# A change to a kernel

A Trainium2 kernel in raw Bass. Each change is traced through the code before it is run; then its result is given, and at the end why.

## The inputs

From the reference program:

~~~python
D_MODEL = 1024
BATCH = 1
SEQ = 512
DEPTH = 2
CHUNK = 64
N_MIXERS = 2
RWKV_HEAD = 64
RWKV_HEADS = D_MODEL // RWKV_HEAD
DECAY_LORA = 64
AAA_LORA = 64
MV_LORA = 32
GATE_LORA = 160
GN_EPS = 64e-5
CONV_WIDTH = 31
FFN_CONV_WIDTH = 3
D_FF = 2816
MEM_TOKENS = 256
XATTN_HEADS = 4
XATTN_HEAD_DIM = D_MODEL // XATTN_HEADS
NORM_EPS = 1e-6
LN_EPS = 1e-5
DEPTH_2 = 1
Q_BLOCK = 128
GLA_HEADS = 4
GLA_DK = 64
GLA_DV = 128
GLA_LOWRANK = 16
GLA_TAU = 16.0
FOX_HEADS = 8
FOX_HD = 64
CONV_W = 3
EPS = 1e-6
GLA_WIDTH = GLA_HEADS * GLA_DV
FOX_WIDTH = FOX_HEADS * FOX_HD
IN_SPLITS = (GLA_HEADS * GLA_DK, GLA_HEADS * GLA_DK, GLA_WIDTH, GLA_WIDTH, GLA_LOWRANK,
             FOX_WIDTH, FOX_WIDTH, FOX_WIDTH, FOX_HEADS, D_MODEL, D_MODEL)
IN_COLS = sum(IN_SPLITS)
IN_OFFSETS = tuple(int(v) for v in np.cumsum(IN_SPLITS)[:-1])
_drawn_inputs = setup_inputs
def setup_inputs(seed=0):
    out = dict(first_inputs(seed))
    for name, value in second_inputs(seed + 1).items():
        if name != "x":
            out[name + "_2"] = value
    return out
def setup_inputs(seed=0):
    import zlib
    import numpy as np
    out = dict(_drawn_inputs(seed))
    spreads = {}
    factors = {'mem_norm_g': 4.211,
     'norm_xattn_g': 6.365,
     'rwkv_w1': 2.908,
     'rwkv_w2': 2.832,
     'rwkv_ln_b': 3.326,
     'conv_b_in': 4.234,
     'conv_ln_b': 4.352,
     'conv_b_out': 2.736,
     'norm_mix_g_2': 3.566,
     'gla_alpha_b_2': 3.462,
     'gla_out_norm_g_2': 8.0,
     'fox_q_norm_g_2': 8.0,
     'fox_k_norm_g_2': 8.0,
     'gate_b_2': 3.801,
     'norm_ffn_g_2': 12.033,
     'conv_b_2': 16.646,
     'norm_final_g_2': 7.821}
    for name, (base, spread) in spreads.items():
        noise = np.random.default_rng([zlib.crc32(name.encode()), seed]).standard_normal(out[name].shape)
        drawn = base * np.exp(spread * noise) if base else spread * noise
        out[name] = __import__('jax').numpy.asarray(drawn.astype(out[name].dtype))
    for name, factor in factors.items():
        out[name] = (out[name] * factor).astype(out[name].dtype)
    return out
~~~

## The kernel

This version passes the check below. Parts that the changes do not touch are left out, as marked.

~~~python
from contextlib import ExitStack
import numpy as np
import concourse.bass as bass
from concourse import mybir
F32 = mybir.dt.float32
F32R = mybir.dt.float32r
ALU = mybir.AluOpType
ACT = mybir.ActivationFunctionType
AX = mybir.AxisListType
P = 128
D = 1024
KT = D // P
T = 512
MEM = 256
FF = 2816
FT = FF // P
BLOCKS = 8
SLOTS = 4
CH = 64
# ... lines 20 to 60 left out
def constants():
# ... lines 62 to 68 left out
    core = [(ss // 16 == tt // 16) & (ss < tt),
            (ss // 16 == tt // 16) & (tt < ss),
            (ss // 32 == tt // 32) & (ss // 16 != tt // 16) & (tt < ss),
            (ss // 32 != tt // 32) & (tt < ss),
            ss < tt, ss <= tt, ss == tt]
    scan = np.broadcast_to(f(np.arange(T) % CH != 0)[None, :], (P, T))
    prep = np.zeros((P, 4, 8), np.float32)
    for k in range(4):
        prep[:64, k, 2 * k] = 1
        prep[64:, k, 2 * k + 1] = 1
    bsel = np.zeros((P, 4, P), np.float32)
# ... lines 80 to 85 stand in the diff
    for h in range(8):
        negsel[32 + h, h, :] = -1
    return {
# ... lines 89 to 98 stand in the diff
        self.eng, self.sem, self.base, self.n, self.at = eng, sem, 0, 0, None
    def step(self, ins):
        ins.then_inc(self.sem, 1)
        self.n += 1
    def wait(self, back=0):
        v = self.base + self.n - back
        self.eng.wait_ge(self.sem, v if self.at is None else self.at + v)
    def enter(self, i, stride):
        self.base, self.n, self.at = self.base + self.n, 0, i * stride
    def leave(self, rounds, stride):
        assert self.n == stride, (self.n, stride)
        self.base, self.n, self.at = self.base + stride * rounds, 0, None
# ... lines 111 to 114 left out
        for what, n in counts.items():
# ... lines 116 to 122 left out
def build_program(nc, dram):
# ... lines 124 to 171 left out
    with ctx:
# ... lines 173 to 175 left out
        def at(name, shape, dtype, offset):
            assert offset + size(shape) <= nc.sbuf_usable_end, (name, offset)
            return nc.alloc_sbuf_tensor_at(name, shape, dtype, offset=offset)
# ... lines 179 to 203 left out
        ident, ones, blk64 = (common[:, j * P:(j + 1) * P] for j in range(3))
# ... lines 205 to 213 left out
        seq = {n: seqs[:, j] for j, n in enumerate("wakrv")}
        v_at = cursor[0] - 16384
        yx_at = cursor[0]
# ... lines 217 to 219 left out
        bsel = at("bsel", [P, 4, P], F32, rstd_at)
# ... lines 221 to 232 left out
        def core(name, shape):
            r = next(r for r in room if r[0] + size(shape) <= r[1])
            r[0] += size(shape)
            return at("core_" + name, shape, F32, r[0] - size(shape))
        def both(name, *shape):
            return [core(f"{name}{g}", [P, *shape, CH]) for g in range(2)]
        c_core = place("c_core", [P, 7, CH])
        m_n16, m_a, m_be, ident64 = c_core[:, 0, :], c_core[:, 1:4, :], c_core[:, 4:6, :], c_core[:, 6, :]
# ... lines 241 to 247 stand in the diff
        cursor[0] = zone
        keys = place("keys", [P, KT, MEM])
        vals = place("vals", [P, KT, MEM])
# ... lines 251 to 310 left out
        psum = ctx.enter_context(nc.psum_tensor("psum", [P, 8, T], F32))
        bank = [psum[:, i, :] for i in range(8)]
        raw_in = [sem(f"raw_in{i}") for i in range(SLOTS)]
        x_in = [sem(f"x_in{j}") for j in range(4)]
        par_in, common_in, selk_in, ccore_in, cpost_in, xagain_in = (
            sem(n) for n in ("par_in", "common_in", "selk_in", "ccore_in", "cpost_in", "xagain_in"))
# ... lines 317 to 328 left out
        dve_chain, act_chain = sem("dve_chain"), sem("act_chain")
        bsel_in, kss_ready, rn_ready, bsel_mm, kk_ready = (
            sem(n) for n in ("bsel_in", "kss_ready", "rn_ready", "bsel_mm", "kk_ready"))
# ... lines 332 to 334 left out
        core_in, core_x, core_v, core_a, core_s = ([sem(f"core_{e}{g}") for g in range(2)] for e in ("in", "x", "v", "a", "s"))
# ... lines 336 to 357 left out
        UC = SLOTS
        SC = 2
        def numbered(names, per=1, first=()):
# ... lines 361 to 371 stand in the diff
            if isinstance(i, int):
                return table[what, i + ahead]
            return i * (table[what, 2] - table[what, 1]) + (table[what, 2] - (2 - ahead) * (table[what, 2] - table[what, 1]))
        LOWS_FIRST = (UNIT0["g2"] + 3) // SLOTS
        assert UNIT0["g2"] < LOWS_FIRST * SLOTS <= UNIT0["g2"] + SLOTS
        block = ctx.enter_context(nc.Block())
        @block.sync
        def _(sp):
            for j in range(4):
                sp.dma_start(xt[:, 2 * j:2 * j + 2, 1:T + 1], dram["x"][:, 2 * j:2 * j + 2, :]).then_inc(x_in[j], 16)
            sp.dma_start(common[:, :], dram["c_common"]).then_inc(common_in, 16)
            sp.dma_start(par[:, :], dram["par"]).then_inc(par_in, 16)
            sp.dma_start(selk[:, :, :], dram["c_prep"].rearrange("p (k h) -> p k h", k=4)).then_inc(selk_in, 16)
            sp.dma_start(c_core[:, :, :], dram["c_core"].rearrange("p (k t) -> p k t", t=CH)).then_inc(ccore_in, 16)
            with sp.Fori(0, UNITS // SLOTS) as i:
                for s in range(SLOTS):
                    sp.wait_ge(split_done, i * SLOTS + s + 1)
                    sp.dma_start(raw[:, s, :], dram["weights"][i * SLOTS + s]).then_inc(raw_in[s], 16)
        @block.gpsimd
        def _(pool):
# ... lines 392 to 394 left out
                    pool.tensor_tensor(wl[:, s, :], raw[:, s, :], wh[:, s, :].bitcast(F32),
                                       ALU.subtract).then_inc(split_done, 1)
            def core_stage(i, c, n):
# ... lines 398 to 404 stand in the diff
                        pool.wait_ge(core_x[g], when(X_AT, "N", i, 1))
                        pool.tensor_copy(WA[g][:, :, :, :], seqs[:, 0:2, i + (8 * g + 2), :, :]).then_inc(core_s[g], 1)
                if n:
                    for g in range(2):
                        if c:
                            pool.wait_ge(core_in[g], when(IN_AT, "KM", i, 0))
# ... lines 411 to 430 left out
        def _(pe):
# ... lines 432 to 525 left out
            def key_norms(p):
                pe.wait_ge(rn_ready, 1)
                pe.wait_ge(bsel_in, 16)
# ... lines 529 to 552 left out
            def inside(q, out, lhsT, rhs, start=True, stop=True):
                ins = []
                for h in range(2):
                    p = slice(CH * h, CH * h + CH)
                    ins.append(pe.matmul(out(q)[p, :], lhsT(q)[p, :], rhs(q)[p, :], start=start, stop=stop))
                return ins
            def across(q, out, lhsT, rhs, start=True, stop=True):
                ins = []
                for h in range(2):
                    p, o = slice(CH * h, CH * h + CH), slice(CH * (1 - h), CH * (1 - h) + CH)
                    ins.append(pe.matmul(out(q)[o, :], lhsT(q)[p, :], rhs(q)[p, :], start=start, stop=stop))
                return ins
            def done(sems, g, q, ins):
                if q == 3:
                    for i in ins:
                        i.then_inc(sems[g], 1)
            def slot(g, b, half):
                return lambda q: bank[4 * g + b][:, half * 256 + q * CH:half * 256 + (q + 1) * CH]
# ... lines 571 to 574 left out
            def of(buf, j=None):
                return lambda q: buf[:, q, :] if j is None else buf[:, j, q, :]
# ... lines 577 to 583 left out
            def core_km(g, q):
                inside(q, split_slots(g, 0, 3), of(AK[g], 1), lambda q: WRE[g][:, q, :, :])
                done(core_in, g, q, inside(q, split_slots(g, 3, 4), of(VS[g]), eye))
            def core_m2(g, q):
                inside(q, slot(g, 0, 0), of(AN0[g]), of(ND[g]))
                done(core_in, g, q, inside(q, slot(g, 0, 1), of(ND[g]), of(AN0[g])))
            def core_x_(g, q):
                across(q, slot(g, 2, 0), of(WR[g], 0), of(SS[g]), stop=False)
                done(core_x, g, q, across(q, slot(g, 2, 0), of(BE[g], 0), of(KTV[g], 1), start=False))
            def core_m4(g, q):
                inside(q, slots(g, 0), of(T1M[g], 2), lambda q: T1M[g][:, 0:2, q, :])
                done(core_in, g, q, inside(q, slot(g, 1, 0), of(T1M[g], 1), of(T1M[g], 2)))
            def core_u(g, q):
                done(core_x, g, q, across(q, slot(g, 2, 1), of(TF[g]), of(XX[g])))
            def core_m8(g, q):
# ... lines 599 to 607 stand in the diff
                inside(q, slot(g, 1, 1), of(KTV[g], 0), of(KTV[g], 1), stop=False)
                done(core_in, g, q, inside(q, slot(g, 1, 1), of(AT[g]), of(UU[g]), start=False))
            def core_tt(g, q):
                across(q, slot(g, 1, 0), of(TBZ[g], 0), eye)
                done(core_x, g, q, across(q, slot(g, 1, 1), of(AN[g], 0), of(TBZ[g], 0)))
            def core_t32(g, q):
                done(core_x, g, q, across(q, slot(g, 0, 0), of(TBZ[g], 1), of(TBZ[g], 2)))
                done(core_in, g, q, inside(q, slot(g, 1, 1), of(TBZ[g], 2), of(TBZ[g], 1)))
            def core_z(g, q):
                done(core_x, g, q, across(q, slot(g, 1, 0), of(AN[g], 1), of(TBZ[g], 0)))
            def core_t64(g, q):
                done(core_x, g, q, across(q, slot(g, 1, 1), of(TBZ[g], 1), of(TBZ[g], 2)))
            def held(i):
                if not isinstance(i, int):
# ... lines 622 to 640 stand in the diff
                        held(i)
                    if n:
                        pe.wait_ge(core_a[g], when(ACT_AT, "M2", i, 1))
                        held(i)
                        core_m4(g, 0)
                        core_m4(g, 1)
                    if c:
                        pe.wait_ge(core_a[g], when(ACT_AT, "X", i, 0))
# ... lines 649 to 655 left out
                for g in range(2):
                    if n:
                        pe.wait_ge(core_a[g], when(ACT_AT, "M4", i, 1))
                        pe.wait_ge(core_v[g], when(DVE_AT, "M4", i, 1))
                        held(i)
                    if n > 1:
                        pe.wait_ge(core_s[g], when(POOL_AT, "WA", i, 2))
                        held(i)
                    for q in range(4):
                        if n:
# ... lines 666 to 692 stand in the diff
                    held(i)
# ... lines 694 to 721 stand in the diff
                    core_n(g, q, lambda q: seq["a"][:, 8 * g, q, :], lambda q: seq["w"][:, 8 * g, q, :])
            core_round(-1, 0, 2)
            with pe.Fori(0, NCH - 2) as i:
                core_round(i, 2, 2)
            core_round(NCH - 2, 2, 1)
            core_round(NCH - 1, 2, 0)
            for g in range(2):
                pe.wait_ge(core_v[g], DVE_AT["T64", NCH - 1])
                pe.wait_ge(core_a[g], ACT_AT["Y", NCH - 1])
# ... lines 731 to 740 left out
            pe.wait_ge(cpost_in, 16)
            pe.wait_ge(evacuated, plan("g2", "tile") + 8 + UC)
            for k in range(KT + 2):
                if k < KT:
# ... lines 745 to 751 stand in the diff
                    n = k - 2
                    pe.wait_ge(post_sq, n + 1)
                    if n >= 4:
                        pe.wait_ge(post_ln, n - 3)
                    pe.matmul(bank[2 + n % 4][:, :], blk64, sq[:, n % 2, :], start=True, stop=True).then_inc(var_pe, 1)
# ... lines 757 to 1036 left out
        def _(act):
# ... lines 1038 to 1041 left out
            def weight_high(u, i=None, per=SLOTS):
# ... lines 1043 to 1054 left out
                act.activation(wh[:, s, :], raw[:, s, :], ACT.Identity).then_inc(split_hi, 1)
# ... lines 1056 to 1070 left out
            def mix_part(m):
# ... lines 1072 to 1076 left out
                act.activation(sq[:, m % 2, :], x(k), ACT.Identity, scale=omu[:, c:c + 1]).then_inc(part_ready, 1)
            def mix_high(name, k0, k1):
                to = mixh[MIX_TO[name]]
                for k in range(k0, k1):
                    m = MIXES.index(name) * KT + k
                    act.wait_ge(val_ready, plan("mixk", "val") + m + 1)
                    act.activation(to[:, k, :], tmp[:, m % 2, :], ACT.Identity).then_inc(hi_ready, 1)
                    if m + 2 < len(MIXES) * KT:
                        mix_part(m + 2)
            def high_part(stage, to, n=T, count=KT):
                g0, v0 = plan(stage, "split"), plan(stage, "val")
                with act.Fori(0, count // 2) as i:
                    for s in range(2):
                        act.wait_ge(val_ready, i * 2 + (v0 + s + 1))
                        hold()
                        act.activation(to[:, i * 2 + s, 0:n], tmp[:, (g0 + s) % 2, 0:n],
                                       ACT.Identity).then_inc(hi_ready, 1)
# ... lines 1094 to 1097 left out
            def seq_tile(stage, i, name, j):
                used(stage, i)
                act.activation(seq[name][:, 8 * (j // 4):8 * (j // 4) + 8, j % 4, :],
                               bank_of(plan(stage, "tile") + i).rearrange("p (c t) -> p c t", t=CH),
                               ACT.Identity).then_inc(evacuated, 1)
# ... lines 1103 to 1118 left out
            def deltas_normed(stage, buf, per, norm, gain=None, split=True, bias=None, h=acth):
# ... lines 1120 to 1122 left out
                def four(i):
                    for s in range(4):
# ... lines 1125 to 1142 left out
                        act.activation(h[:, i * 4 + s, :], tmp[:, (g0 + s) % 2, :], ACT.Identity).then_inc(hi_ready, 1)
# ... lines 1144 to 1159 left out
                weight_high(u)
            act.wait_ge(omu_ready, 1)
            total_rms("norm0")
            assert plan("mixk", "split") == 0
# ... lines 1164 to 1170 stand in the diff
            key_tile(1)
            mix_high("w", 6, 8)
            key_tile(2)
            mix_high("r", 0, 4)
# ... lines 1175 to 1229 left out
            def core_evac(g, to, b, c0, c1):
                src = psum.rearrange("p b t -> p (b t)")[:, (4 * g + b) * T + c0:(4 * g + b) * T + c1]
                act.activation(to, src.rearrange("p (j t) -> p j t", t=CH), ACT.Identity).then_inc(core_a[g], 1)
            def wide(buf):
                return buf.rearrange("p m q t -> p (m q) t")
            def core_copies(i, c, n):
                for g in range(2):
                    if n:
                        act.wait_ge(core_in[g], when(IN_AT, "M2", i, 1))
                        core_evac(g, wide(T1M[g][:, 1:3]), 0, 0, 512)
                    if c:
                        act.wait_ge(core_x[g], when(X_AT, "X", i, 0))
                        core_evac(g, XX[g][:, :, :], 2, 0, 256)
                for g in range(2):
                    if n:
                        act.wait_ge(core_in[g], when(IN_AT, "M4", i, 1))
                        act.activation(T1M[g][:, 2, :, :], bank[4 * g + 1][:, 0:256].rearrange("p (j t) -> p j t", t=CH),
                                       ACT.Identity)
                        act.wait_ge(core_v[g], when(DVE_AT, "M4", i, 1))
                        core_evac(g, T1M[g][:, 1, :, :], 0, 256, 512)
# ... lines 1250 to 1282 stand in the diff
            core_copies(NCH - 2, 2, 1)
            core_copies(NCH - 1, 2, 0)
            for g in range(2):
                act.wait_ge(core_v[g], DVE_AT["T64", NCH - 1])
# ... lines 1287 to 1293 stand in the diff
                else:
                    act.wait_ge(tile_full, plan("g2", "full") + 1 + 3 * (j // 4) + j % 4)
                act.activation(g_all[:, j, :], bank_of(plan("g2", "tile") + j)[:, :],
                               ACT.Identity).then_inc(evacuated, 1)
# ... lines 1298 to 1300 left out
            def post_ln_(k):
                act.wait_ge(var_pe, k + 1)
                act.activation(grs[:, k, :], bank[2 + k % 4][:, :], ACT.Ln, bias=b_gn, scale=1.0 / CH).then_inc(post_ln, 1)
            for k in range(KT):
                half, q = divmod(k, 4)
# ... lines 1306 to 1308 left out
                act.activation(sq[:, k % 2, :].rearrange("p (c t) -> p c t", t=CH),
                               seq["r"][:, 8 * half:8 * half + 8, q, :], ACT.Square).then_inc(post_sq, 1)
# ... lines 1311 to 1317 left out
            for k in range(KT):
                act.wait_ge(val_ready, v0 + k + 1)
                act.activation(acth[:, k, :], tmp[:, (g0 + k) % 2, :], ACT.Identity).then_inc(hi_ready, 1)
# ... lines 1321 to 1344 left out
            def values_by_token(l):
                for j in range(4):
                    act.wait_ge(vt_mm, 4 * l + j + 1)
                    act.activation(vtok[:, j // 2, (j % 2) * T:(j % 2 + 1) * T], bank[4 + j],
                                   ACT.Identity).then_inc(vt_ready, 1)
            def memory_side():
# ... lines 1351 to 1354 left out
                for part, kept in enumerate((memh, meml)):
                    act.dma_start(dram["memn"][part], kept[:, :, :].bitcast(F32)).then_inc(mem_out, 16)
                evac("kv0", lambda k: vals[:, k - 8, :], n=MEM, count=8, skip=8)
                values_by_token(0)
            def attention(l):
# ... lines 1360 to 1379 left out
                for h in range(4):
                    act.wait_ge(pt_mm, 4 * l + h + 1)
                    act.activation(probt[:, h % 2, 1, :], bank[7], ACT.Identity).then_inc(pt_a, 1)
                    if h < 2:
                        exps(h + 2)
                    for j in range(2 * h, 2 * h + 2):
# ... lines 1386 to 1388 left out
                        act.activation(tmp[:, (g0 + j) % 2, :], bank_of(t), ACT.Identity).then_inc(evacuated, 1)
                        act.wait_ge(evacuated, t + 1 + UC)
                        act.activation(headh[:, j, :], tmp[:, (g0 + j) % 2, :], ACT.Identity).then_inc(hi_ready, 1)
                deltas_normed(f"xo{l}", delta1, 1, f"norm_ffn{l}")
            def ffn(l):
# ... lines 1394 to 1397 left out
                with act.Fori(0, FT // 2) as i:
# ... lines 1399 to 1404 left out
                    for s in range(2):
                        act.wait_ge(val_ready, i * 2 + (v0 + s + 1))
                        hold()
                        act.activation(hidh[:, i * 2 + s, :], tmp[:, (g0 + s) % 2, :],
                                       ACT.Identity).then_inc(hi_ready, 1)
# ... lines 1410 to 1635 left out
        def _(dve):
# ... lines 1637 to 1641 left out
            mul, add, sub = ALU.mult, ALU.add, ALU.subtract
# ... lines 1643 to 1666 left out
            def residual_normed(stage, buf, norm, gain, acc, col=0, h=acth, l=actl):
# ... lines 1668 to 1672 left out
                with dve.Fori(0, KT // 2) as i:
                    for s in range(2):
# ... lines 1675 to 1683 left out
                        for j, b in enumerate(acc):
                            dve.wait_ge(sq_ready, i * (2 * n) + (sq0 + n * s + j + 1))
                            dve.wait_ge(sq_used, i * (2 * n) + (sq0 + n * (s - 1) + j + 1 + SC))
                            dve.tensor_tensor(b[:, :], b[:, :], sq[:, (n * s + j) % 2, :], add).then_inc(sq_used, 1)
# ... lines 1688 to 1695 left out
            for k in range(KT):
                dve.wait_ge(sq_ready, plan("norm0", "sq") + k + 1)
                dve.wait_ge(sq_used, plan("norm0", "sq") + k + SC)
                dve.tensor_tensor(rstd[:, :], rstd[:, :], sq[:, k % 2, :], add).then_inc(sq_used, 1)
            dve.wait_ge(par_in, 16)
            dve.tensor_scalar(omu[:, 0:6 * KT], par[:, PCOL["mu"]:PCOL["mu"] + 6 * KT], -1.0, 1.0, mul, add)
            dve.tensor_scalar(omu[:, 6 * KT:7 * KT], par[:, PCOL["k_a"]:PCOL["k_a"] + KT], -1.0, 1.0,
                              mul, add).then_inc(omu_ready, 1)
# ... lines 1704 to 1707 left out
            def mix_value(m):
# ... lines 1709 to 1711 left out
                dve.scalar_tensor_tensor(out=tmp[:, m % 2, :], in0=xt[:, k, 0:T], scalar=pc("mu", k + MU[name] * KT),
                                         in1=sq[:, m % 2, :], op0=mul, op1=add).then_inc(val_ready, 1)
# ... lines 1714 to 1737 left out
            def chunks(ap):
                return ap.rearrange("p (c t) -> p c t", t=CH)
            def cumulate(k):
                half, q = divmod(k, 4)
# ... lines 1742 to 1748 left out
            def scans(p):
                if p >= 2:
                    dve.wait_ge(prep_done, p)
                for k in (2 * p, 2 * p + 1):
# ... lines 1753 to 1770 left out
                    dve.tensor_tensor(A_, chunks(k_), A_, mul).then_inc(scan_ready, 1)
# ... lines 1772 to 1800 left out
            dve.wait_ge(ccore_in, 16)
            def quarter(b, half):
                return b[:, half * 256:half * 256 + 256].rearrange("p (q t) -> p q t", t=CH)
# ... lines 1804 to 1816 stand in the diff
                dve.tensor_tensor(to, quarter(bank[4 * g + b], half), other, add).then_inc(core_v[g], 1)
            def core_state(g, i):
                s_ = SS[g][:, :, :]
                keep = plast[:, i + 8 * g, :].rearrange("p (q o) -> p q o", o=1).to_broadcast([P, 4, CH])
                dve.wait_ge(core_in[g], when(IN_AT, "S", i, 0))
                chain.step(dve.tensor_tensor(s_, quarter(bank[4 * g + 1], 1), s_, add))
                chain.wait()
                dve.tensor_tensor(s_, s_, keep, mul).then_inc(core_v[g], 1)
            def core_sums(i, c, n):
# ... lines 1826 to 1862 stand in the diff
                        ins = dve.tensor_tensor(
                            BE[g][:, j, :, :].rearrange("p (b q) t -> p b q t", b=2),
# ... lines 1865 to 1877 stand in the diff
                core_sums(i, 2, 2)
                chain.leave(NCH - 2, 4)
            core_sums(NCH - 2, 2, 1)
# ... lines 1881 to 1887 stand in the diff
            for k in range(0, KT, 2):
                y_, v_ = ([seq_tile(n, k // 4, (k + s) % 4) for s in range(2)] for n in "rv")
                for s in range(2):
                    dve.wait_ge(post_a, k + s + 1)
                    chain.step(dve.scalar_tensor_tensor(out=y_[s], in0=y_[s], scalar=pc("ln_g", k + s),
                                                        in1=chunks(grs[:, k + s, :]), op0=mul, op1=mul))
# ... lines 1894 to 1897 left out
                for s in range(2):
                    chain.wait(1 - s)
                    dve.wait_ge(lo_ready, plan("post", "split") + k + s + 1)
                    dve.tensor_tensor(chunks(tmp[:, (plan("post", "split") + s) % 2, :]), y_[s],
                                      chunks(g_all[:, k + s, :]), mul).then_inc(val_ready, 1)
# ... lines 1903 to 1956 left out
            def ffn(l):
# ... lines 1958 to 1972 left out
                with dve.Fori(0, FT // 2) as i:
# ... lines 1974 to 1986 left out
                    for s in range(4):
# ... lines 1988 to 1990 left out
                        dve.scalar_tensor_tensor(out=to, in0=cu[:, s, 0:T], scalar=pc("ffn_dw", col),
                                                 in1=to, op0=mul, op1=add).then_inc(conv_ready, 1)
# ... lines 1993 to 1999 left out
                if l == 1:
                    residual_normed("down1", delta2, "norm_h", ["final_norm_g", "norm_mix_g_2"], [acc_x, acc_y])
                    dve.wait_ge(sq_used, plan("norm_h", "sq") + 2 * KT + SC)
                    dve.scalar_tensor_tensor(out=acc_y[:, :], in0=acc_x[:, :], scalar=EPS, in1=acc_y[:, :],
                                             op0=mul, op1=add).then_inc(acc_ready, 1)
# ... lines 2005 to 2292 left out
def blocks_of(blocks):
    blocks = list(blocks) + [np.zeros((P, P), np.float32)] * (-len(blocks) % BLOCKS)
# ... lines 2295 to 2367 left out
def kernel(**inputs):
# ... lines 2369 to 2372 left out
    dram = {n[3:]: nc.dram_tensor(n, a.shape, F32, kind="ExternalInput").ap() for n, a in arrays.items()}
    dram["out"] = nc.dram_tensor("out_x", (P, KT, T), F32, kind="ExternalOutput").ap()
    dram["memn"] = nc.dram_tensor("memn", (2, P, KT, MEM), F32, kind="Internal").ap()
# ... lines 2376 to 2379 left out
~~~

## The check

Each version is built for the chip and then run in the instruction-level simulator with its race detector on. The run must end, and the outputs must be finite and agree with the reference within bounds. A version can fail by a data race, a semaphore race, a deadlock, NaN or inf, wrong values, a read of memory that it has not written, or a refusal by the build. The simulator fills memory that was never written with NaN and refuses most reads of bytes that still belong to an earlier tile.

## Change 1, to the kernel above

~~~diff
--- before.py
+++ after.py
@@ -80,6 +80,7 @@
     for k in range(4):
         bsel[2 * k, k, :64] = 1
         bsel[2 * k + 1, k, 64:] = 1
+    centre = f((s + 64) % P == t) - f((s // 64) != (t // 64)) / 64
     gla = f(same64 & (s <= t))
     fox = np.where(t <= s, 0.0, -1e30).astype(np.float32)
     negsel = np.zeros((P, 8, P), np.float32)
@@ -89,10 +90,10 @@
         "c_common": common,
         "c_prep": prep.reshape(P, -1),
         "c_core": np.concatenate([f(m) for m in core], 1),
-        "c_post": bsel.reshape(P, -1),
+        "c_post": np.concatenate([bsel.reshape(P, -1), centre], 1),
         "c_hybrid": np.concatenate([scan, gla, fox, negsel.reshape(P, -1)], 1),
     }
-CONST_COLS = {"c_common": 3 * P, "c_prep": 4 * 8, "c_core": 7 * CH, "c_post": 4 * P,
+CONST_COLS = {"c_common": 3 * P, "c_prep": 4 * 8, "c_core": 7 * CH, "c_post": 5 * P,
               "c_hybrid": T + 2 * P + 8 * P}
 class Chain:
     def __init__(self, eng, sem):
@@ -241,7 +242,7 @@
         ND, AN0, CC, AT, TF, XX, UU, SS, VS = (both(n, 4) for n in ("nd", "an", "cc", "at", "tf", "x", "u", "s", "vs"))
         T1M, TBZ, WRE = both("t1m", 3, 4), both("tbz", 3, 4), both("wre", 4, 3)
         AN_NEXT, AN, BE, KTV, WA, WR, AK = (both(n, 2, 4) for n in ("an_next", "an12", "be", "ktv", "wa", "wr", "ak"))
-        c_post = at("c_post", [P, 4, P], F32, yx_at)
+        c_post = at("c_post", [P, 5, P], F32, yx_at)
         grs = at("grs", [P, KT, T], F32, zone)
         delta0 = at("delta0", [P, 2, T], F32, yx_at + 10240)
         g_all = at("g_all", [P, KT, T], F32, zone + 16384)
@@ -361,11 +362,11 @@
             done = list(first) + [(what, c + ahead) for c in range(-1, NCH) for what, ahead in names
                                   if 0 <= c + ahead < NCH and (what, c + ahead) != ("S", NCH - 1)]
             return {step: per * (n + 1) for n, step in enumerate(done)}
-        IN_AT = numbered((("M2", 1), ("M4", 1), ("M8", 1), ("Y", 0), ("T4", 1), ("S", 0), ("AM", 1), ("T32", 1), ("KM", 1)), 2)
-        X_AT = numbered((("X", 0), ("U", 0), ("N", 2), ("TT", 1), ("T32", 1), ("Z", 1), ("T64", 1)), 2, [("N", 0)])
-        ACT_AT = numbered((("M2", 1), ("X", 0), ("M4", 1), ("U", 0), ("AN", 1), ("M8", 1), ("Y", 0), ("TT", 1), ("AM", 1),
-                           ("Z", 1), ("KM", 1)))
-        DVE_AT = numbered((("M4", 1), ("M8", 1), ("N", 2), ("T4", 1), ("S", 0), ("CC", 1), ("T32", 1), ("BE", 1), ("T64", 1)),
+        IN_AT = numbered((("M2", 1), ("M4", 1), ("M8", 1), ("T4", 1), ("S", 0), ("AM", 1), ("T32", 1), ("KM", 1)), 2)
+        X_AT = numbered((("X", 0), ("U", 0), ("N", 2), ("Y", 0), ("TT", 1), ("T32", 1), ("Z", 1), ("T64", 1)), 2, [("N", 0)])
+        ACT_AT = numbered((("M2", 1), ("X", 0), ("M4", 1), ("U", 0), ("M8", 1), ("Y", 0), ("TT", 1), ("AM", 1),
+                           ("Z", 1), ("KM", 1), ("AN", 2)), 1, [("AN", 0)])
+        DVE_AT = numbered((("M4", 1), ("M8", 1), ("T4", 1), ("S", 0), ("CC", 1), ("N", 2), ("T32", 1), ("BE", 1), ("T64", 1)),
                           1, [("N", 0)])
         POOL_AT = numbered((("WR", 0), ("WA", 2), ("SB", 1)))
         def when(table, what, i, ahead):
@@ -398,7 +399,7 @@
                 if c:
                     for g in range(2):
                         if c > 1:
-                            pool.wait_ge(core_in[g], when(IN_AT, "Y", i, -1))
+                            pool.wait_ge(core_x[g], when(X_AT, "Y", i, -1))
                         pool.tensor_copy(WR[g][:, :, :, :], seqs[:, 0:4:3, i + 8 * g, :, :]).then_inc(core_s[g], 1)
                 if n > 1:
                     for g in range(2):
@@ -599,9 +600,9 @@
                 inside(q, slot(g, 0, 0), of(T1M[g], 2), of(TBZ[g], 0))
                 done(core_in, g, q, inside(q, slot(g, 1, 0), of(T1M[g], 1), of(T1M[g], 2)))
             def core_y(g, q):
-                inside(q, slot(g, 2, 0), of(SS[g]), of(WR[g], 1), stop=False)
-                inside(q, slot(g, 2, 0), of(KTV[g], 1), of(BE[g], 1), start=False, stop=False)
-                done(core_in, g, q, inside(q, slot(g, 2, 0), of(UU[g]), of(CC[g]), start=False))
+                across(q, slot(g, 2, 0), of(SS[g]), of(WR[g], 1), stop=False)
+                across(q, slot(g, 2, 0), of(KTV[g], 1), of(BE[g], 1), start=False, stop=False)
+                done(core_x, g, q, across(q, slot(g, 2, 0), of(UU[g]), of(CC[g]), start=False))
             def core_t4(g, q):
                 done(core_in, g, q, inside(q, slot(g, 0, 0), of(T1M[g], 2), of(TBZ[g], 0)))
             def core_s_(g, q):
@@ -622,19 +623,25 @@
                     pe.sem_inc(pe_held, 1)
             def core_round(i, c, n):
                 for g in range(2):
+                    if n:
+                        if c:
+                            pe.wait_ge(core_v[g], when(DVE_AT, "T32", i, 0))
+                        else:
+                            pe.wait_ge(core_v[g], when(DVE_AT, "N", i, 1))
+                        held(i)
+                        core_m2(g, 0)
                     if c:
                         pe.wait_ge(core_s[g], when(POOL_AT, "WR", i, 0))
                         pe.wait_ge(core_v[g], when(DVE_AT, "BE", i, 0))
                         pe.wait_ge(core_a[g], when(ACT_AT, "KM", i, 0))
                         held(i)
-                    else:
-                        pe.wait_ge(core_v[g], when(DVE_AT, "N", i, 1))
-                        held(i)
-                    for q in range(4):
+                    for q in range(1, 4):
                         if n:
                             core_m2(g, q)
                         if c:
-                            core_x_(g, q)
+                            core_x_(g, q - 1)
+                    if c:
+                        core_x_(g, 3)
                 for g in range(2):
                     if c:
                         pe.wait_ge(core_v[g], when(DVE_AT, "T64", i, 0))
@@ -666,27 +673,29 @@
                             core_m8(g, q)
                         if n > 1:
                             core_n(g, q, of(WA[g], 1), of(WA[g], 0))
+                for g in range(2):
+                    if n:
+                        pe.wait_ge(core_a[g], when(ACT_AT, "M8", i, 1))
+                        pe.wait_ge(core_v[g], when(DVE_AT, "M8", i, 1))
                     if c:
                         pe.wait_ge(core_a[g], when(ACT_AT, "U", i, 0))
-                        held(i)
-                        for q in range(4):
+                    held(i)
+                    if n:
+                        core_t4(g, 0)
+                        core_t4(g, 1)
+                    for q in range(4):
+                        if c:
                             core_y(g, q)
+                        if n and q < 2:
+                            core_t4(g, q + 2)
+                        if c and n:
+                            core_s_(g, q)
                 if not n:
                     return
-                for g in range(2):
-                    pe.wait_ge(core_a[g], when(ACT_AT, "M8", i, 1))
-                    pe.wait_ge(core_v[g], when(DVE_AT, "M8", i, 1))
-                    held(i)
-                    for q in range(4):
-                        core_t4(g, q)
-                    if c:
-                        for q in range(4):
-                            core_s_(g, q)
                 for g in range(2):
                     if c:
                         pe.wait_ge(core_a[g], when(ACT_AT, "Y", i, 0))
                         pe.wait_ge(core_v[g], when(DVE_AT, "S", i, 0))
-                        held(i)
                     else:
                         pe.wait_ge(core_v[g], when(DVE_AT, "T4", i, 1))
                     pe.wait_ge(core_s[g], when(POOL_AT, "SB", i, 1))
@@ -694,28 +703,48 @@
                     for q in range(4):
                         core_tt(g, q)
                         core_am(g, q)
+                def keys_free(g):
+                    if n > 1:
+                        pe.wait_ge(core_v[g], when(DVE_AT, "N", i, 2))
+                    else:
+                        pe.wait_ge(core_v[g], when(DVE_AT, "CC", i, 1))
+                    held(i)
                 for g in range(2):
                     pe.wait_ge(core_a[g], when(ACT_AT, "TT", i, 1))
                     held(i)
                     for q in range(4):
                         core_t32(g, q)
-                for g in range(2):
-                    pe.wait_ge(core_v[g], when(DVE_AT, "CC", i, 1))
                     pe.wait_ge(core_a[g], when(ACT_AT, "AM", i, 1))
                     held(i)
-                    core_km(g, 0)
-                    core_km(g, 1)
-                    pe.wait_ge(core_v[g], when(DVE_AT, "T32", i, 1))
-                    held(i)
-                    for q in (2, 3):
-                        core_km(g, q)
-                        core_z(g, 2 * q - 4)
-                        core_z(g, 2 * q - 3)
-                for g in range(2):
-                    pe.wait_ge(core_a[g], when(ACT_AT, "Z", i, 1))
-                    held(i)
-                    for q in range(4):
-                        core_t64(g, q)
+                    if g == 0:
+                        core_km(g, 0)
+                        core_km(g, 1)
+                keys_free(0)
+                pe.wait_ge(core_v[0], when(DVE_AT, "T32", i, 1))
+                held(i)
+                for q in (2, 3):
+                    core_z(0, 2 * q - 4)
+                    core_km(0, q)
+                    core_z(0, 2 * q - 3)
+                core_km(1, 0)
+                pe.wait_ge(core_v[1], when(DVE_AT, "T32", i, 1))
+                held(i)
+                core_z(1, 0)
+                core_z(1, 1)
+                core_km(1, 1)
+                core_z(1, 2)
+                core_z(1, 3)
+                keys_free(1)
+                pe.wait_ge(core_a[0], when(ACT_AT, "Z", i, 1))
+                held(i)
+                for q in (2, 3):
+                    core_t64(0, 2 * q - 4)
+                    core_km(1, q)
+                    core_t64(0, 2 * q - 3)
+                pe.wait_ge(core_a[1], when(ACT_AT, "Z", i, 1))
+                held(i)
+                for q in range(4):
+                    core_t64(1, q)
             pe.wait_ge(ccore_in, 16)
             for g in range(2):
                 for q in range(4):
@@ -745,7 +774,7 @@
                     half, q = divmod(k, 4)
                     if k >= 2:
                         pe.wait_ge(post_v, k - 1)
-                    pe.matmul(bank[k % 2][:, :], blk64, seq["r"][:, 8 * half:8 * half + 8, q, :], start=True, stop=True)
+                    pe.matmul(bank[k % 2][:, :], c_post[:, 4, :], seq["r"][:, 8 * half:8 * half + 8, q, :], start=True, stop=True)
                     pe.matmul(bank[6 + k % 2][:, :], c_post[0:8, q, :], bonus[0:8, half, :],
                               start=True, stop=True).then_inc(mean_pe, 1)
                 if k >= 2:
@@ -1164,7 +1193,7 @@
             mix_part(0)
             mix_part(1)
             mix_high("k", 0, 8)
-            act.dma_start(bsel[:, :, :], dram["c_post"].rearrange("p (k m) -> p k m", k=4)).then_inc(bsel_in, 16)
+            act.dma_start(bsel[:, :, :], dram["c_post"][:, 0:4 * P].rearrange("p (k m) -> p k m", k=4)).then_inc(bsel_in, 16)
             mix_high("w", 0, 4)
             key_tile(0)
             mix_high("w", 4, 6)
@@ -1250,33 +1279,35 @@
                     if c:
                         act.wait_ge(core_x[g], when(X_AT, "U", i, 0))
                         core_evac(g, UU[g][:, :, :], 2, 256, 512)
-                    if n:
-                        act.wait_ge(core_v[g], when(DVE_AT, "N", i, 1))
-                        act.activation(wide(AN[g]), wide(AN_NEXT[g]), ACT.Identity).then_inc(core_a[g], 1)
                 if n:
                     for g in range(2):
                         act.wait_ge(core_in[g], when(IN_AT, "M8", i, 1))
                         core_evac(g, T1M[g][:, 2, :, :], 1, 0, 256)
                 if c:
                     for g in range(2):
-                        act.wait_ge(core_in[g], when(IN_AT, "Y", i, 0))
+                        act.wait_ge(core_x[g], when(X_AT, "Y", i, 0))
                         core_evac(g, seq["r"][:, i + 8 * g, :, :], 2, 0, 256)
                 if not n:
                     return
                 for g in range(2):
                     act.wait_ge(core_x[g], when(X_AT, "TT", i, 1))
                     core_evac(g, wide(TBZ[g][:, 1:3]), 1, 0, 512)
-                for g in range(2):
                     act.wait_ge(core_v[g], when(DVE_AT, "CC", i, 1))
                     core_evac(g, AT[g][:, :, :], 2, 256, 512)
                 for g in range(2):
                     act.wait_ge(core_x[g], when(X_AT, "Z", i, 1))
                     core_evac(g, TBZ[g][:, 2, :, :], 1, 0, 256)
-                for g in range(2):
                     act.wait_ge(core_in[g], when(IN_AT, "KM", i, 1))
                     act.activation(KTV[g].rearrange("p j (b q) t -> p b j (q t)", b=2),
                                    psum[:, 4 * g + 2:4 * g + 4, 256:512].rearrange("p b (j t) -> p b j t", j=2),
                                    ACT.Identity).then_inc(core_a[g], 1)
+                    if n > 1:
+                        next_blocks(g, i, 2)
+            def next_blocks(g, i, ahead):
+                act.wait_ge(core_v[g], when(DVE_AT, "N", i, ahead))
+                act.activation(wide(AN[g]), wide(AN_NEXT[g]), ACT.Identity).then_inc(core_a[g], 1)
+            for g in range(2):
+                next_blocks(g, -1, 1)
             core_copies(-1, 0, 2)
             with act.Fori(0, NCH - 2) as i:
                 core_copies(i, 2, 2)
@@ -1287,7 +1318,7 @@
                 act.wait_ge(core_a[g], ACT_AT["Y", NCH - 1])
             act.dma_start(xt[:, :, 1:T + 1], dram["x"]).then_inc(xagain_in, 16)
             act.dma_start(mem[:, :, :], dram["mem"]).then_inc(mem_in, 16)
-            act.dma_start(c_post[:, :, :], dram["c_post"].rearrange("p (k m) -> p k m", k=4)).then_inc(cpost_in, 16)
+            act.dma_start(c_post[:, :, :], dram["c_post"].rearrange("p (k m) -> p k m", k=5)).then_inc(cpost_in, 16)
             for j in range(KT):
                 if j % 4 == 3:
                     act.wait_ge(units_used, UNIT0["g2"] + j // 4 + 1 + UC)
@@ -1804,13 +1835,12 @@
             def every(m):
                 return m.rearrange("p (o t) -> p o t", o=1).to_broadcast([P, 4, CH])
             def core_decays(g, i, ahead):
-                b = bank[4 * g + 3]
                 dve.wait_ge(core_x[g], when(X_AT, "N", i, ahead))
-                chain.step(dve.tensor_tensor(ND[g][:, :, :], quarter(b, 0), every(m_n16), mul))
-                dve.tensor_tensor(AN0[g][:, :, :], quarter(b, 1), every(m_a[:, 0, :]), mul)
-                dve.tensor_tensor(AN_NEXT[g][:, 0, :, :], quarter(b, 1), every(m_a[:, 1, :]), mul)
-            def core_decays_end(g, back):
-                dve.tensor_tensor(AN_NEXT[g][:, 1, :, :], quarter(bank[4 * g + 3], 1), every(m_a[:, 2, :]), mul)
+                chain.step(dve.tensor_tensor(ND[g][:, :, :], quarter(bank[4 * g + 3], 0), every(m_n16), mul))
+                dve.tensor_tensor(AN0[g][:, :, :], quarter(bank[4 * g + 3], 1), every(m_a[:, 0, :]), mul)
+            def core_between(g, j):
+                dve.tensor_tensor(AN_NEXT[g][:, j, :, :], quarter(bank[4 * g + 3], 1), every(m_a[:, 1 + j, :]), mul)
+            def core_first(g, back):
                 chain.wait(back)
                 dve.tensor_tensor(T1M[g][:, 0, :, :], ND[g][:, :, :], every(ident64), add).then_inc(core_v[g], 1)
             def core_add(g, b, half, to, other):
@@ -1826,37 +1856,49 @@
                 for g in range(2):
                     dve.wait_ge(core_in[g], when(IN_AT, "M4", i, 1))
                     core_add(g, 0, 0, TBZ[g][:, 0, :, :], T1M[g][:, 0, :, :])
-                dve.wait_ge(core_in[0], when(IN_AT, "M8", i, 1))
-                core_add(0, 0, 0, TBZ[0][:, 0, :, :], TBZ[0][:, 0, :, :])
-                if n > 1:
-                    dve.wait_ge(core_a[0], when(ACT_AT, "AN", i, 1))
-                    core_decays(0, i, 2)
-                    core_decays_end(0, 0)
-                dve.wait_ge(core_in[1], when(IN_AT, "M8", i, 1))
-                core_add(1, 0, 0, TBZ[1][:, 0, :, :], TBZ[1][:, 0, :, :])
-                if n > 1:
-                    dve.wait_ge(core_a[1], when(ACT_AT, "AN", i, 1))
-                    core_decays(1, i, 2)
-                dve.wait_ge(core_in[0], when(IN_AT, "T4", i, 1))
-                core_add(0, 0, 0, TBZ[0][:, 0, :, :], TBZ[0][:, 0, :, :])
-                if n > 1:
-                    core_decays_end(1, 0)
-                if c:
-                    core_state(0, i)
-                dve.wait_ge(core_in[1], when(IN_AT, "T4", i, 1))
-                core_add(1, 0, 0, TBZ[1][:, 0, :, :], TBZ[1][:, 0, :, :])
-                if c:
-                    core_state(1, i)
-                for g in range(2):
+                def eighths(g):
+                    dve.wait_ge(core_in[g], when(IN_AT, "M8", i, 1))
+                    core_add(g, 0, 0, TBZ[g][:, 0, :, :], TBZ[g][:, 0, :, :])
+                def blocks(g):
+                    dve.wait_ge(core_in[g], when(IN_AT, "T4", i, 1))
+                    core_add(g, 0, 0, TBZ[g][:, 0, :, :], TBZ[g][:, 0, :, :])
+                def outputs_mask(g):
                     dve.wait_ge(core_in[g], when(IN_AT, "AM", i, 1))
                     dve.tensor_tensor(CC[g][:, :, :], quarter(bank[4 * g + 2], 0), every(m_be[:, 1, :]),
                                       mul).then_inc(core_v[g], 1)
-                for g in range(2):
+                def merged(g):
                     dve.wait_ge(core_x[g], when(X_AT, "T32", i, 1))
                     dve.tensor_tensor(TBZ[g][:, 0, :, :], quarter(bank[4 * g], 0), TBZ[g][:, 0, :, :], add)
                     dve.wait_ge(core_in[g], when(IN_AT, "T32", i, 1))
                     dve.tensor_tensor(TBZ[g][:, 1, :, :], quarter(bank[4 * g + 1], 1), TBZ[g][:, 1, :, :],
                                       add).then_inc(core_v[g], 1)
+                eighths(0)
+                if n > 1:
+                    dve.wait_ge(core_a[0], when(ACT_AT, "AN", i, 1))
+                    core_decays(0, i, 2)
+                eighths(1)
+                blocks(0)
+                if n > 1:
+                    core_between(0, 0)
+                if c:
+                    core_state(0, i)
+                blocks(1)
+                if c:
+                    core_state(1, i)
+                outputs_mask(0)
+                if n > 1:
+                    core_between(0, 1)
+                    core_first(0, 2 if c else 0)
+                outputs_mask(1)
+                if n > 1:
+                    dve.wait_ge(core_a[1], when(ACT_AT, "AN", i, 1))
+                    core_decays(1, i, 2)
+                merged(0)
+                if n > 1:
+                    core_between(1, 0)
+                    core_between(1, 1)
+                    core_first(1, 0)
+                merged(1)
                 for g in range(2):
                     dve.wait_ge(core_a[g], when(ACT_AT, "KM", i, 1))
                     for j in range(2):
@@ -1865,13 +1907,14 @@
                             psum[:, 4 * g + 2:4 * g + 4, j * P:(j + 1) * P].rearrange("p b (q t) -> p b q t", t=CH),
                             m_be[:, j, :].rearrange("p (b q t) -> p b q t", b=1, q=1).to_broadcast([P, 2, 2, CH]), mul)
                     ins.then_inc(core_v[g], 1)
-                for g in range(2):
                     dve.wait_ge(core_x[g], when(X_AT, "T64", i, 1))
                     core_add(g, 1, 1, TF[g][:, :, :], TBZ[g][:, 0, :, :])
             for g in range(2):
                 dve.memset(SS[g][:, :, :], 0.0)
                 core_decays(g, -1, 1)
-                core_decays_end(g, 0)
+                core_between(g, 0)
+                core_between(g, 1)
+                core_first(g, 0)
             core_sums(-1, 0, 2)
             with dve.Fori(0, NCH - 2) as i:
                 chain.enter(i, 4)
@@ -1881,7 +1924,7 @@
             for k in range(KT):
                 y_, v_ = (seq_tile(n, k // 4, k % 4) for n in "rv")
                 dve.wait_ge(mean_pe, k + 1)
-                dve.scalar_tensor_tensor(out=y_, in0=chunks(bank[k % 2]), scalar=-1.0 / CH, in1=y_, op0=mul, op1=add)
+                dve.tensor_copy(y_, chunks(bank[k % 2]))
                 dve.tensor_tensor(v_, chunks(bank[6 + k % 2]), v_, mul).then_inc(post_v, 1)
             dve.wait_ge(evacuated, plan("g2", "tile") + 8 + UC)
             dve.wait_ge(post_v, KT)
~~~

### Trace

1. Hunks in order.
- `centre` is added and `c_post` grows to 5*P columns, both host and SBUF at `yx_at`.
- IN_AT, X_AT, ACT_AT and DVE_AT are renumbered: Y moves to X_AT, AN becomes ahead 2 with a first entry, and N moves after CC in DVE_AT.
- The Pool WR copy waits on `core_x` Y.
- `core_y` turns from `inside` into `across` (bank 4g+2, half 0).
- PE rounds: M2/X, T4/Y/S, and KM/Z/T64 are reordered, with `keys_free`.
- The post mean uses `c_post[:, 4, :]`, and the `bsel` DMA takes a slice.
- ACT: AN moves to the end of the round (`next_blocks`), and AT and KTV are re-looped.
- DVE: decays are split into `core_decays`, `core_between` and `core_first`, and reordered. The post mean becomes a `tensor_copy`.

2. Constants. `centre[s, t]` is 1 where t is s+64 mod 128, minus 1/64 where the halves differ. The matmul swaps the halves back and subtracts the mean over the same 64 source rows. Since `across` leaves y of each head in the other half, this undoes the swap. `c_post` is 640 columns, 2560 bytes, below `yx_at + 10240` where `delta0` starts. `bsel` takes columns 0:4P, which match k=4. `tensor_copy` from PSUM to SBUF on DVE is legal. This closes.

3. PSUM bank 4g+2 around Y. X, U and Y are now all `across`; the Trainium skill (the PSUM page) names different row tiles in one bank as a collision. AM, which feeds `bank[4 * g + 2]` half 0 for CC, is issued after `pe.wait_ge(core_a[g], when(ACT_AT, "Y", i, 0))`, so Y is complete and evacuated. The next X follows the wait on ACT KM and DVE BE. This closes on those waits.

4. KM writes. BE and KTV read banks 4g+2 and 4g+3, with `b` picking q//2, so q = 0,1 land in bank 4g+2 and q = 2,3 in bank 4g+3. `core_km(0, 0)` follows the AM wait; ACT's AT copy itself waits on DVE CC, so both readers of bank 4g+2 are finished. q = 2,3 follow `keys_free(g)`, which waits for DVE N(i+2), the reader of bank 4g+3. In the n=1 round it waits for CC, later on DVE than the previous N. The order holds.

5. DVE order against DVE_AT, g=0: M4, eighths (M8), blocks (T4), S, outputs_mask (CC), core_first (N), merged (T32), BE, T64. The table lists the same order, and g=1 also fits. Chain steps per round: decays 0, state 0, state 1, decays 1, which is 4, matching `chain.leave(NCH - 2, 4)`. `core_first(0, 2)` stands after three steps and waits for the first. `core_first(1, 0)` waits for all four. These match.

6. ACT order against ACT_AT: M2, X, M4, U, M8, Y, TT, AM, Z, KM, AN per g, with `next_blocks` twice before the first round for AN(0). The AN(1) to AN(2) distance is M2, X, M4, U, M8, Y, TT, AM, Z, KM, AN, which is 11, the full round. No disagreement.

7. Is the symbolic `when` linear for every entry? It computes the stride as `table[what, 2] - table[what, 1]`. For an ahead-1 entry those lie in c=1 and c=0, both full rounds. For an ahead-2 entry they lie in c=0 and c=-1, and c=-1 lacks every ahead-0 entry. The stride is right only if no ahead-0 entry comes after the ahead-2 entry in the list.
- DVE_AT: S stands before N. N(1) to N(2): T32, BE, T64, M4, M8, T4, S, CC, N = 9, the full round. Right.
- POOL_AT: WA(1) to WA(2): SB, WR, WA = 3. Right.
- X_AT: the list is X, U, N, Y, TT, T32, Z, T64, 8 entries, each worth 2, so 16 per round. Y (ahead 0) stands after N.

8. X_AT with numbers: N(0)=2. c=-1: N(1)=4, TT(0)=6, T32=8, Z=10, T64=12. c=0: X=14, U=16, N(2)=18, Y(0)=20, TT=22, T32=24, Z=26, T64=28. c=1: X=30, U=32, N(3)=34. The formula gives stride 18-4=14, so in the loop the wait is 18 at i=0 (right), 32 at i=1 (true 34), and 46 at i=2 (true 50). At i=5 the wait is 88 while the true value is 98. Before the change, Y was not in X_AT, and N(1) to N(2) was 7 entries, equal to the round.

9. Who uses it? `dve.wait_ge(core_x[g], when(X_AT, "N", i, ahead))` in `core_decays(g, i, 2)`. At i=1, g=0, 32 is reached by U(1). PE issues U before N(3), so the wait says nothing about N(3). The read that follows is `quarter(bank[4 * g + 3], 0)`, which the `core_n` matmuls write.

10. Does another wait cover it for g=0? DVE has just run `eighths(0)`, waiting on `core_in[0]` M8(i+1). PE issues, for each q, `core_m8(g, q)` and then `core_n(g, q, ...)`. M8's increment is on its q=3 matmuls, and `core_n(0, 3)` comes after those. So the M8 wait covers `core_n` for q=0..2 only. The other wait is ACT AN(i+1), raised at the end of the previous round, before these matmuls. Nothing orders `core_n(0, 3)` before the DVE reads of bank 3 at i>=1.

11. For g=1: `core_decays(1, i, 2)` follows `outputs_mask(1)`, which waits for AM(i+1), issued by PE well after N. Matmuls complete in program order by the Trainium skill (TensorE page), so that case is covered. Only g=0 is exposed.

12. Could the weak wait be harmless? `core_n(0, 3)` writes the last 64 columns of a quarter in bank 3, while DVE reads that whole quarter. The Trainium skill (PSUM page) says a TensorE write and a VectorE read in one bank and quadrant must be ordered by a semaphore. In time the eighths add on DVE probably gives N room to land, so values may come out right, but the accesses stay unordered.

13. The other new waits: X_AT Y, TT, Z and T64 use c=1 minus c=0 or later, stride 16, right. Y for WR at ahead -1 gives table[Y,2] - 48, which is Y(0) at i=1, and at i=0 is below it, harmless.

14. Weighing: the tables, banks and centring agree with the code except for the stride of X_AT N. From the second loop trip DVE reads bank 3 of group 0 with no order after the q=3 decay matmuls. The forecast is a race found by the detector between a PE write and a DVE read in PSUM. A semaphore fault or wrong values are less likely, as the increments themselves are in order.

Verdict before the run: it fails with a data race (chance of passing: 8 in 100).

### Result

The version failed with a data race.

~~~text
PsumBankConflict: PSUM bank conflict (core 0): DVE READ(psum) and the earlier PE WRITE(psum) both use PSUM bank 3, partitions 0-31, and nothing orders them: the earlier instruction is PE instruction #2349 and engine DVE is only synchronized with PE instructions through #2345.
Prior Instruction I-2797 :  PE Matmult out=[dt.float32@psum_set+1984:[[4096, 64], [1, 64]]] in=[dt.float32@core_wa0_115_set+33216:[[512, 64], [1, 64]], dt.float32@core_wa0_115_set+32960:[[512, 64], [1, 64]]] start_tensor_calc=True stop_tensor_calc=True tile_size=(64, 64) tile_position=(64, 0)  update:S[core_x0]++1
Current Instruction I-17761 : DVE TensorTensor wait:S[core_x0]>=R[DVE_tmp_17758] out=[dt.float32@core_nd0_83_set:[[256, 128], [1, 256]]] in=[dt.float32@psum_set+1536:[[4096, 128], [1, 256]], dt.float32@c_core_82_set:[[448, 128], [0, 4], [1, 64]]] op=AluOpType.mult  update:S[dve_chain]++1
~~~

## Trying a fix

Steps 7 to 10 found it: the wait of I-17761 on `core_x0` counts `N` with stride 14, not 16, so the q=3 `core_n` matmul (#2349, bank 3) is uncovered past #2345. A full-round stride is needed; `N` at ahead 1 in Pool has a different first distance.

~~~diff
--- before.py
+++ after.py
@@ -373,5 +373,5 @@
             if isinstance(i, int):
                 return table[what, i + ahead]
-            return i * (table[what, 2] - table[what, 1]) + (table[what, 2] - (2 - ahead) * (table[what, 2] - table[what, 1]))
+            return i * (table[what, 3] - table[what, 2]) + (table[what, 2] - (2 - ahead) * (table[what, 3] - table[what, 2]))
         LOWS_FIRST = (UNIT0["g2"] + 3) // SLOTS
         assert UNIT0["g2"] < LOWS_FIRST * SLOTS <= UNIT0["g2"] + SLOTS
@@ -404,5 +404,5 @@
                 if n > 1:
                     for g in range(2):
-                        pool.wait_ge(core_x[g], when(X_AT, "N", i, 1))
+                        pool.wait_ge(core_x[g], when(X_AT, "TT", i, 0) if c else when(X_AT, "N", i, 1))
                         pool.tensor_copy(WA[g][:, :, :, :], seqs[:, 0:2, i + (8 * g + 2), :, :]).then_inc(core_s[g], 1)
                 if n:
~~~

`N` now waits for 18, 34, 50, the true counts. Entries with equal distances keep their values. Pool's ahead-1 wait would be 2 instead of 4 on the first trip, so it takes `TT` of chunk i: counts 6, 22, 38, issued after `N` of chunk i+1 and independent of this `WA` copy, so no cycle arises. The remaining risk is a fault that the early stop hid, in the reordered rounds, left-out waits or swapped output halves. Chance of passing: 82 in 100.

The patched version passed the check.

The run confirms the stride change: the race on bank 3 is gone and no hidden fault appeared; it was not run on a chip. The patch cures the fault but adds order. On Pool's first looped trip the `Y` wait before `WR` already asks 52 - 48 = 4, the count of `N` for chunk 1, for both groups. The `TT` wait therefore gives up some room to copy `WA` early. The Pool edit was not tested alone.

## Why change 1 failed

The deciding rule is the one that step 12 names, and the message reports its breach: a TensorE write and a VectorE read in one bank and quadrant at once collide, even at disjoint columns, as here, and the read can return wrong data.

Before the change no ahead-0 entry followed N in `X_AT`, so its stride equalled a round. A chip is exposed too; whether the two meet in time is not run.

The trace in hindsight. The forecast was right, and steps 7 to 10 decided it. The message pairs a write at column 448 of the bank with a read of columns 0 to 255. The next read in `core_decays`, `quarter(bank[4 * g + 3], 1)`, takes columns 256 to 511 under the same wait, so it can also read bytes that this write has yet to replace. Its remark that N probably has room to land is a guess. Steps 3, 4 and 10 lean on left-out `core_am`, `split_slots` and `core_n`. The patched version keeps the reordered rounds, the swapped halves and the centring, so the check accepted what steps 2 to 6 and 13 accept. Steps 9 and 13 miss Pool's wait for N at ahead 1, which uses the same stride of 14. At i=2 it asks 32 where N(3) counts 34. Pool's `Y` wait before `WR` asks 36 on that trip, for both groups, and covers it.

To carry over. When an entry is moved or added in a numbered schedule whose loop stride is a difference of two table rows, recompute that difference for every entry and check that it equals the increments of one full loop round. A row that lies in a shorter opening round can make it too small, as for an entry that runs two rounds ahead with an ahead-0 entry after it in the list.
